# A change to a kernel

A Trainium2 kernel in raw Bass. Each change is traced through the code before it is run; then its result is given, and at the end why.

## The inputs

From the reference program:

~~~python
D_MODEL = 1024
BATCH = 1
SEQ = 512
DEPTH = 1
DEC_BATCH = 8
DEC_SEQ = 4
PAST_LEN = 4096
PAGE_SIZE = 128
D_RNN = D_MODEL
N_LRU_BLOCKS = 16
LRU_BLOCK = D_RNN // N_LRU_BLOCKS
LRU_CONV_W = 4
LRU_C = 8.0
D_CONV = D_MODEL
CONF_CONV_W = 31
N_EXPERTS = 16
N_GROUPS = 4
EXPERTS_PER_GROUP = N_EXPERTS // N_GROUPS
TOP_K = 2
D_EXPERT = D_MODEL // 2
N_IN = 2 * D_RNN + 2 * D_CONV + 2 * D_MODEL
SPLITS = [D_RNN, 2 * D_RNN, 2 * D_RNN + D_CONV, 2 * D_RNN + 2 * D_CONV, 2 * D_RNN + 2 * D_CONV + D_MODEL]
RMS_EPS = 1e-6
LN_EPS = 1e-5
kernel_name = 'hawk_conformer_moe_adaln_step'
~~~

The reference program's inputs, by name, type and shape:

~~~text
x_prompt: float32 [1, 512, 1024]
x_sample: float32 [8, 4, 1024]
state_lru_h: float32 [1, 8, 1024]
state_lru_conv: float32 [1, 8, 3, 1024]
state_conf_conv: float32 [1, 8, 30, 1024]
c_prompt: float32 [1, 1024]
c_sample: float32 [8, 1024]
w_ada: float32 [1, 1024, 6144]
b_ada: float32 [1, 6144]
g_mix: float32 [1, 1024]
g_ffn: float32 [1, 1024]
w_in: float32 [1, 1024, 6144]
b_in: float32 [1, 6144]
lru_conv_w: float32 [1, 4, 1024]
lru_conv_b: float32 [1, 1024]
lru_wa: float32 [1, 16, 64, 64]
lru_ba: float32 [1, 1024]
lru_wx: float32 [1, 16, 64, 64]
lru_bx: float32 [1, 1024]
lru_lambda: float32 [1, 1024]
w_lru_o: float32 [1, 1024, 1024]
conf_conv_w: float32 [1, 31, 1024]
conf_conv_b: float32 [1, 1024]
conf_ln_g: float32 [1, 1024]
conf_ln_b: float32 [1, 1024]
w_conf_o: float32 [1, 1024, 1024]
w_out: float32 [1, 1024, 1024]
w_router: float32 [1024, 16]
b_router: float32 [16]
w_gate: float32 [1, 16, 1024, 512]
w_up: float32 [1, 16, 1024, 512]
w_down: float32 [1, 16, 512, 1024]
g_final: float32 [1024]
~~~

## The kernel

This version passes the check below. Parts that the changes do not touch are left out, as marked.

~~~python
from contextlib import ExitStack
import concourse.bass as bass
from concourse import mybir
F32 = mybir.dt.float32
F32R = mybir.dt.float32r
BF16 = mybir.dt.bfloat16
I32 = mybir.dt.int32
ALU = mybir.AluOpType
ACT = mybir.ActivationFunctionType
AX = mybir.AxisListType.X
P = 128
D = 1024
KC = D // P
TP = 512
NS, TS = 8, 4
TSAMP = NS * TS
T = TP + TSAMP
HALF = T // 2
NSEQ = 1 + NS
TILES = [P, P, P, P, TSAMP]
NT = len(TILES)
GC = 4
GW = GC * P
CT = 32
W3, W30 = 3, 30
# ... lines 26 to 34 left out
MAX_OVER = 2 * T * 4 // (4 * P + 1)
RMS_EPS, LN_EPS = 1e-6, 1e-5
# ... lines 37 to 43 stand in the diff
    s += [("in", G_BC), ("co", 0), ("in", G_BC + 1), ("co", 1)]
    s += [("in", G_BL), ("lo", 0), ("in", G_BL + 1), ("lo", 1)]
    return [(kind, g, c) for kind, g in s for c in range(2)]
def build(nc, a):
    stream = weight_stream()
    split_no, split_at = {}, []
    for n, (kind, g, c) in enumerate(stream):
        if kind in ("in", "lo"):
            split_no[n] = len(split_at)
            split_at.append(n)
    HW = GW // 2
    PIECE = KC * HW
    with ExitStack() as ctx:
        def sb(name, shape, dt=F32):
            return ctx.enter_context(nc.sbuf_tensor(name, shape, dt))
        def sem(name):
            return ctx.enter_context(nc.semaphore(name))
        with ExitStack() as under:
            under.enter_context(nc.sbuf_tensor("raw_place", [P, 2 * PIECE], F32))
            w_hi = under.enter_context(nc.sbuf_tensor("w_hi", [P, 2, KC, HW], F32R))
            w_lo = under.enter_context(nc.sbuf_tensor("w_lo", [P, 2, KC, HW], F32R))
        with ExitStack() as under:
            under.enter_context(nc.sbuf_tensor("unit_raw_place", [P, RAWS * UNIT], F32))
            slot_a = under.enter_context(nc.sbuf_tensor("slot_a", [P, 2, UNIT], F32R))
        ring_a = sb("ring_a", [P, 6 * PIECE])
# ... lines 69 to 72 left out
        region_c = sb("region_c", [P, 13080])
        with ExitStack() as under:
            hm_hi = under.enter_context(nc.sbuf_tensor("hm_hi", [P, KC, T], F32R))
            z_lo = under.enter_context(nc.sbuf_tensor("z_lo", [P, KC, T], F32R))
        with ExitStack() as under:
            under.enter_context(nc.sbuf_tensor("x1_place", [P, 4352 + NT * D], F32))
            xgt_lo = under.enter_context(nc.sbuf_tensor("xgt_lo", [P, KC, P], F32R))
        region_b = sb("region_b", [P, 12288])
        with ExitStack() as under:
            hm_lo = under.enter_context(nc.sbuf_tensor("hm_lo", [P, KC, T], F32R))
        with ExitStack() as under:
            under.enter_context(nc.sbuf_tensor("xg_place", [P, 2 * D], F32))
            xgt_hi = under.enter_context(nc.sbuf_tensor("xgt_hi", [P, KC, P], F32R))
            under.enter_context(nc.sbuf_tensor("act_place", [P, DE], F32))
            act_hi = under.enter_context(nc.sbuf_tensor("act_hi", [P, DE // P, P], F32R))
            under.enter_context(nc.sbuf_tensor("yb_place", [P, 4 * D], F32))
            act_lo = under.enter_context(nc.sbuf_tensor("act_lo", [P, DE // P, P], F32R))
        region_d = sb("region_d", [P, 8704])
        region_e = sb("region_e", [P, 2176])
        def carve(region, at, dims):
            n = 1
            for d in dims:
                n *= d
            v = region[:, at:at + n]
            if len(dims) == 2:
                return v.rearrange("p (a b) -> p a b", a=dims[0])
            if len(dims) == 3:
                return v.rearrange("p (a b c) -> p a b c", a=dims[0], b=dims[1])
# ... lines 101 to 111 stand in the diff
        z = carve(region_c, KC * T, (KC, T))
        u = carve(region_c, 2 * KC * T, (KC, W3 + T))
        merged = carve(region_c, 2 * KC * T, (KC, T))
        hm = carve(region_b, 4352, (KC, T))
        glu = carve(region_b, 4352, (KC, W30 + T))
        glu_s = region_b[:, 8944:8944 + KC * NS * (W30 + TS)].rearrange(
# ... lines 118 to 121 left out
        ln_sq = carve(region_b, 4352, (KC, T))
        dc_sum = carve(region_d, 6528 + 2 * T, (T,))
        tt = carve(region_b, 4352, (GC, T))
        ii = carve(region_b, 4352 + GC * T, (GC, T))
        rec = carve(region_b, 4352 + 2 * GC * T, (GC, T))
        x1 = carve(region_b, 4352, (NT, D))
        gt1_bc = carve(region_b, 0, (2, D))
# ... lines 129 to 137 stand in the diff
        hft = carve(region_d, 2 * D, (2, KC, P))
        xg = [region_d[:, 0:D], region_d[:, D:2 * D], region_e[:, 0:D]]
        xgt = carve(region_d, 2 * D, (KC, P))
        act_g = carve(region_d, 3 * D, (DE,))
# ... lines 142 to 159 left out
        ident = sb("ident", [P, P])
        ones = sb("ones", [P, P])
        tri = sb("tri", [P, P], BF16)
        ones_b = sb("ones_b", [P, P], BF16)
        rt = sb("rt", [P, KC, NVEC])
# ... lines 165 to 171 stand in the diff
        ssq = sb("ssq", [P, NT])
        rstd = sb("rstd", [P, NT])
# ... lines 174 to 181 left out
        valid = sb("valid", [P, NT])
# ... lines 183 to 189 stand in the diff
        acc_scr = nc.dram_tensor("acc_scr", (T + CAP, D), F32, kind="Internal").ap()
        rb = region_b[:, 2 * D:2 * D + 8 * NT * NE].rearrange("p (j t e) -> p j t e", j=8, t=NT)
# ... lines 192 to 218 left out
        ovt = sb("ovt", [P, 1 + MAX_OVER], I32)
        ov4 = sb("ov4", [P, NE])
        ovkey = sb("ovkey", [P, NT])
# ... lines 222 to 228 stand in the diff
        z_hi_ok = sem("z_hi_ok")
        z_lo_ok = sem("z_lo_ok")
# ... lines 231 to 242 stand in the diff
        ov_key = sem("ov_key")
# ... lines 244 to 248 left out
        consts = sem("consts")
# ... lines 250 to 266 stand in the diff
        rms_sqrt = sem("rms_sqrt")
        rstd_ok = sem("rstd_ok")
        x_tr = sem("x_tr")
        xt_dve = sem("xt_dve")
        xt_act = sem("xt_act")
        hm_odd = sem("hm_odd")
        hm_even = sem("hm_even")
        samples_ok = sem("samples_ok")
        pairs = sem("pairs")
# ... lines 276 to 355 left out
        piece_of = {key_n: n for n, key_n in enumerate(stream)}
# ... lines 357 to 359 left out
        work = []
# ... lines 361 to 364 left out
        for h, w in ((0, "co"), (1, "co"), (0, "lo"), (1, "lo")):
            g = (G_BC if w == "co" else G_BL) + h
            for m in range(GC):
# ... lines 368 to 373 left out
                if (h, w, m) == (1, "co", GC - 1):
                    work += [(x, 1, c) for c in range(2) for x in ("r", "i")]
            for m in range(GC):
                work += [(w, h, m)]
                if (h, w, m) == (1, "co", 0):
# ... lines 379 to 385 stand in the diff
                units += [(w, e, c) for w in ("gate", "up") for c in range(2)]
# ... lines 387 to 395 left out
        def last_use(n):
            kind, g, c = stream[n]
            return place[(kind, g, 2 * c + 1)]
        split_after = {}
# ... lines 400 to 407 stand in the diff
            if by_act[n]:
                eng.wait_ge(pair_act, sum(by_act[:n + 1]))
            else:
                eng.wait_ge(pair_dve, n + 1 - sum(by_act[:n + 1]))
        def two(v):
# ... lines 413 to 418 stand in the diff
            def do(self, ins):
                ins.then_inc(self.s, 1)
                self.n += 1
                return ins
            def wait(self):
                self.eng.wait_ge(self.s, self.n)
            def wait_but_one(self):
                self.eng.wait_ge(self.s, self.n - 1)
            def link(self, ins):
                self.do(ins)
                self.wait()
# ... lines 430 to 432 left out
        def _(sp):
            def load(n):
                kind, g, c = stream[n]
                if n >= 2:
                    if n - 2 in split_no:
                        sp.wait_ge(w_lo_ok, split_no[n - 2] + 1)
                    else:
# ... lines 440 to 450 stand in the diff
                for j in range(4):
                    sp.dma_start(bias_t[r][CT * j:CT * j + NSEQ, :], a["b_ada"][:, r * CH + j * GW:r * CH + (j + 1) * GW]
# ... lines 453 to 472 stand in the diff
                                 src[0].rearrange("(c b) i j -> b i c j", b=2)[b]).then_inc(bd_in, 16)
            sp.dma_start(wr[:, :, :], a["w_router"].rearrange("(p k) n -> p k n", p=P)).then_inc(bd_in, 16)
            sp.dma_start(br[:, :], a["b_router"].rearrange("(o n) -> o n", o=1).to_broadcast([P, NE]))\
# ... lines 476 to 491 stand in the diff
            rows_at = piece_of[("in", G_BL, 1)] + 1
            for n in range(10, rows_at):
                load(n)
# ... lines 495 to 499 left out
            sp.dma_start(a["ccp"][0, 0], last_glu[0:W30, :]).then_inc(last_out, 16)
# ... lines 501 to 511 left out
            def spread(dst, j, done):
                src = mod_scr[:, j * D:(j + 1) * D]
                sp.dma_start(dst[:, 0, :], src[0:1, :].to_broadcast([P, D])).then_inc(done, 16)
# ... lines 515 to 520 left out
            sp.dma_start(wo[0], cols(a["w_out"], 0)).then_inc(wo_full[0], 16)
            sp.wait_ge(w_lo_ok, len(split_at))
            sp.dma_start(wo[1], cols(a["w_out"], 1)).then_inc(wo_full[1], 16)
            sp.wait_ge(pairs, place[("in", G_BL + 1, GC - 1)] + 1)
# ... lines 525 to 528 left out
            sp.dma_start(a["hs"][0], last_h[TS:TS * NS + 1:TS, :]).then_inc(hrow_out, 16)
# ... lines 530 to 537 left out
            def load_unit(n):
# ... lines 539 to 543 left out
                else:
                    src = a["w_" + w][0, e].rearrange("(p k) n -> p k n", p=P)[:, 4 * c:4 * c + 4, :]
# ... lines 546 to 569 left out
            for t in range(NT):
                sp.dma_start(ya[0:TILES[t], t, :], acc_scr[t * P:t * P + TILES[t], :]).then_inc(rows_in[t], 16)
            for t in range(NT):
                sp.wait_ge(fin_ok, t + 1)
                dst = a["yp"][0, t * P:(t + 1) * P, :] if t < NT - 1 else a["ys"].rearrange("s t d -> (s t) d")
                sp.dma_start(dst, yo[0:TILES[t], t % 2, :]).then_inc(y_out[t % 2], 16)
# ... lines 576 to 581 left out
        def _(pool):
# ... lines 583 to 586 left out
            ch.wait()
            g.affine_select(out=ident[:, :], in_=ident[:, :], compare_op=ALU.not_equal, fill=1.0,
                            base=0, pattern=[[-1, P]], channel_multiplier=1).then_inc(consts, 1)
            g.affine_select(out=tri[:, :], in_=tri[:, :], compare_op=ALU.is_ge, fill=1.0,
                            base=0, pattern=[[-1, P]], channel_multiplier=1).then_inc(consts, 1)
# ... lines 592 to 600 stand in the diff
            def table(dst, pattern, n, cm=0, base=0):
                r = dst.shape[0]
                ch.link(g.iota(iota_tmp[0:r, 0:n], pattern=pattern, base=base, channel_multiplier=cm))
                ch.link(g.tensor_copy(dst, iota_tmp[0:r, 0:n]))
# ... lines 605 to 614 left out
            ch.link(g.memset(valid[:, :], 0.0))
# ... lines 616 to 622 stand in the diff
            def gate_glu(k):
                n = place[("in", G_CB + k // GC, k % GC)]
                pool.wait_ge(pair_act, sum(by_act[:n + 1]))
                g.tensor_tensor(glu[:, k, W30:], glu[:, k, W30:], sg[:, k % 2, :], ALU.mult).then_inc(conv_ok, 1)
            def split_lo(q):
                pool.wait_ge(w_hi_ok, q + 1)
                g.tensor_tensor(w_lo[:, q % 2], raw[split_at[q] % 2], w_hi[:, q % 2].bitcast(F32), ALU.subtract)\
                 .then_inc(w_lo_ok, 1)
# ... lines 631 to 639 left out
            def add_block(k):
                pool.wait_ge(dc_ok, k + 1)
                if k > 1:
# ... lines 643 to 655 stand in the diff
            split_lo(4)
# ... lines 657 to 713 left out
            g.tensor_copy(tok6[:, :, :, 0:2], tokid[:, :, :].unsqueeze(2).to_broadcast([P, NT, NE, 2])).then_inc(tok_ok, 1)
# ... lines 715 to 747 left out
        @block.scalar
# ... lines 749 to 767 stand in the diff
                act.wait_ge(rows_in[t], 16)
                if t:
                    act.wait_ge(ssq_ok, t)
                s_.activation(junk1[0:n, :], xt[0:n, t, :], ACT.Square, accum_out=ssq[0:n, t:t + 1]).then_inc(ssq_ok, 1)
            act.wait_ge(rms_ask, 1)
            s_.activation(nt1[:, :], ssq[:, :], ACT.Sqrt).then_inc(rms_sqrt, 1)
            act.wait_ge(rstd_ok, 1)
# ... lines 775 to 810 stand in the diff
                kind, g, m = work[n]
                act.wait_ge(pairs, n + 1)
                if kind == "in":
                    k = (g % 2) * GC + m
                    bias = rt[:, k, R_BIN + g // 2:R_BIN + g // 2 + 1]
# ... lines 816 to 848 left out
            def first_taps(k):
# ... lines 850 to 854 left out
                ins = s_.activation(dc[:, k, 0:TP], glu[:, k, 0:TP], ACT.Identity, bias=rt[:, k, R_CB:R_CB + 1],
                                    scale=taps[:, 0:1])
# ... lines 857 to 936 left out
            def y_rows(e):
# ... lines 938 to 942 left out
                s_.activation(yb[:, s, :].rearrange("p (h n) -> p h n", h=2), ps[:, 5:7, :], ACT.Copy,
                              scale=w_slot[:, e:e + 1]).then_inc(y_act, 1)
# ... lines 945 to 972 left out
            with act.If(n_over > 0):
                with act.Fori(0, n_over) as k:
                    act.wait_ge(ov_pe, k * 5 + 3)
                    s_.activation(act_g, ps[:, 0, :], ACT.Silu).then_inc(ov_act, 1)
# ... lines 977 to 986 left out
        @block.tensor
# ... lines 988 to 1074 stand in the diff
            def rows_out(src, cols0, n, done):
                for k in range(KC):
# ... lines 1077 to 1082 stand in the diff
                        pe.wait_ge(w_lo_ok, split_no[f] + 1)
                    else:
                        pe.wait_ge(raw_full[f % 2], 16 * (f // 2 + 1))
                    drained(pe, n - 2)
# ... lines 1087 to 1092 left out
                    ins.then_inc(pairs, 1)
                elif kind in ("r", "i"):
# ... lines 1095 to 1108 stand in the diff
                elif kind == "var":
                    drained(pe, n - 2)
# ... lines 1111 to 1126 stand in the diff
                    rows_out(hlast, 0, 33, 2)
            drained(pe, len(work) - 1)
            drained(pe, len(work) - 2)
            pe.wait_ge(merged_ok, KC)
            def w_out(t):
# ... lines 1132 to 1279 left out
        def _(dve):
# ... lines 1281 to 1293 stand in the diff
            def newton(n, lo, hi):
                r, q, w = rstd[0:n, lo:hi], nt1[0:n, lo:hi], ssq[0:n, lo:hi]
                ch.link(v.reciprocal(r, q))
                ch.link(v.tensor_tensor(q, r, r, ALU.mult))
                ch.link(v.scalar_tensor_tensor(q, q, -0.5, w, ALU.mult, ALU.mult))
# ... lines 1299 to 1324 stand in the diff
                v.tensor_scalar(hm[:, k, 0:TP], hm[:, k, 0:TP], amod[:, k, 0:1], modt[:, k, 0:1], ALU.mult, ALU.add)\
                 .then_inc(hm_even, 1)
            def hm_second(k):
# ... lines 1328 to 1352 stand in the diff
            ch.link(v.reciprocal(y2, y2))
# ... lines 1354 to 1363 left out
            def conformer(k):
# ... lines 1365 to 1379 left out
                ch.wait()
# ... lines 1381 to 1385 left out
                v.tensor_scalar(dc[:, k, TP:], dc[:, k, TP:], rt[:, k, R_CB:R_CB + 1], None, ALU.add).then_inc(dc_ok, 1)
# ... lines 1387 to 1761 left out
            for t in range(NT + 1):
# ... lines 1763 to 1776 left out
                ch.wait()
                if t < NT:
                    v.tensor_tensor(xr, xr, y1, ALU.add).then_inc(fin_dve, 1)
                if t:
# ... lines 1781 to 1783 left out
                    if t >= 3:
# ... lines 1785 to 1794 stand in the diff
    import numpy as _np
# ... lines 1796 to 1798 left out
    arrays, aps = {}, {}
    for name in _INS:
        x = _np.ascontiguousarray(inputs[name])
        arrays[f"in_{name}"] = x
# ... lines 1803 to 1808 stand in the diff
~~~

## The check

Each version is built for the chip and then run in the instruction-level simulator with its race detector on. The run must end, and the outputs must be finite and agree with the reference within bounds. A version can fail by a data race, a semaphore race, a deadlock, NaN or inf, wrong values, a read of memory that it has not written, or a refusal by the build. The simulator fills memory that was never written with NaN and refuses most reads of bytes that still belong to an earlier tile.

## Change 1, to the kernel above

~~~diff
--- before.py
+++ after.py
@@ -37,7 +37,8 @@
 assert MORE == 4
 R_LCONV, R_H0, R_CW, R_LW = 0, 24, 32, 63
 R_CB, R_LNG, R_LNB, R_BA, R_BX, R_LAM, R_GMIX, R_LB, R_BIN = 67, 68, 69, 70, 71, 72, 73, 74, 75
-NVEC = 81
+R_BSH, R_BSC, R_C = 81, 82, 83
+NVEC = 92
 G_U, G_GATE, G_CA, G_CB, G_BL, G_BC = 0, 2, 4, 6, 8, 10
 def weight_stream():
     s = [("in", g) for g in (G_CA, G_CB, G_CA + 1, G_CB + 1, G_U, G_U + 1, G_GATE, G_GATE + 1)]
@@ -101,11 +102,13 @@
             return v
         raw = [carve(ring_a, s * PIECE, (KC, HW)) for s in range(2)]
         CH = 4 * GW
-        ada_w = [ring_a[:, 2 * PIECE + i * CH:2 * PIECE + (i + 1) * CH] for i in range(4)] +\
-            [region_c[:, 5120 + i * CH:5120 + (i + 1) * CH] for i in range(3)] + [region_d[:, D:D + CH]]
+        ada_w = [[carve(x, at, (KC, 2 * P)) for x, at in two_of] for two_of in
+                 (((region_d, 4352), (region_d, 6400)), ((region_c, 5120), (region_c, 7168)),
+                  ((region_c, 9216), (region_b, 8704)), ((region_d, 6400), (region_c, 0)))]
+        strips = region_c[:, 11264:11264 + P]
         ada_b = [region_c[:, KC * T + i * CH:KC * T + (i + 1) * CH] for i in range(2)]
-        bias_t = [region_c[:, 11264:11264 + GW], region_d[:, 4352:4352 + GW], region_d[:, 4352 + GW:4352 + 2 * GW]]
-        mod_r = [region_c[:, 11776:11776 + GW], region_d[:, 5376:5376 + GW], region_d[:, 5376 + GW:5376 + 2 * GW]]
+        bias_t = [None, region_d[:, 4352:4352 + GW], region_d[:, 4352 + GW:4352 + 2 * GW]]
+        mod_r = [None, region_d[:, 5376:5376 + GW], region_d[:, 5376 + GW:5376 + 2 * GW]]
         wo = [carve(region_c, KC * T, (KC, GW)), carve(ring_a, 0, (KC, GW))]
         xt = carve(region_c, 0, (NT, D))
         dc = carve(region_c, 0, (KC, T))
@@ -129,9 +132,6 @@
         g2_bc = carve(region_b, 2 * D, (2, D))
         sh2_bc = carve(region_b, 9472, (2, D))
         last_glu = carve(region_b, 10880, (D,))
-        vec = carve(region_d, 0, (D,))
-        sconf = carve(region_d, 6 * D, (2, D))
-        crow = carve(region_d, 3 * D, (D,))
         xc = carve(region_d, 4352, (GC, T))
         last_u = carve(region_d, 7616, (D,))
         hf = carve(region_d, 0, (2, D))
@@ -165,7 +165,8 @@
         sct = sb("sct", [P, KC, CT])
         gate_w = [sb("wa_bd", [P, KC, P]), sb("wx_bd", [P, KC, P])]
         hlast = sb("hlast", [P, KC, 1 + TSAMP])
-        modt = sb("modt", [P, 2 * KC, NSEQ])
+        modt = sb("modt", [P, KC, NSEQ])
+        amul = sb("amul", [P, 2, NSEQ])
         amod = sb("amod", [P, KC, NSEQ])
         sp4 = sb("sp4", [P, KC])
         spt = sb("spt", [P, 4, KC])
@@ -183,7 +184,7 @@
         wr = sb("wr", [P, KC, NE])
         br = sb("br", [P, NE])
         zero_row = region_e[:, 0:D]
-        iota_tmp = region_d[:, 8192:8192 + P].bitcast(I32)
+        iota_tmp = region_d[:, 8448:8448 + P].bitcast(I32)
         ps = ctx.enter_context(nc.psum_tensor("ps", [P, 8, 512], F32))
         mod_scr = nc.dram_tensor("mod_scr", (NSEQ, 6 * D), F32, kind="Internal").ap()
         hf_scr = nc.dram_tensor("hf_scr", (T, D), F32, kind="Internal").ap()
@@ -222,7 +223,7 @@
         raw_full = [sem(f"raw_full{s}") for s in range(2)]
         w_hi_ok = sem("w_hi_ok")
         w_lo_ok = sem("w_lo_ok")
-        ada_in = [sem(f"ada_in{k}") for k in range(KC)]
+        ada_in = [sem(f"ada_in{b}") for b in range(4)]
         ada_more = [sem(f"ada_more{c}") for c in range(2)]
         ada_k = sem("ada_k")
         wo_full = [sem(f"wo_full{h}") for h in range(2)]
@@ -231,12 +232,12 @@
         hm_hi_ok = sem("hm_hi_ok")
         hm_lo_ok = sem("hm_lo_ok")
         zeroed = sem("zeroed")
-        crow_in = sem("crow_in")
-        vec_in = sem("vec_in")
-        sconf_in = sem("sconf_in")
+        params_in = sem("params_in")
+        states_in = sem("states_in")
+        strips_ok = sem("strips_ok")
         bd_in = sem("bd_in")
         rows_in = [sem(f"rows_in{t}") for t in range(NT)]
-        bias_in = [sem(f"bias_in{r}") for r in range(3)]
+        bias_in = [None] + [sem(f"bias_in{r}") for r in (1, 2)]
         ssq_clear = sem("ssq_clear")
         x1_half = sem("x1_half")
         idx_cp = sem("idx_cp")
@@ -250,17 +251,10 @@
         pool_step = sem("pool_step")
         dve_step = sem("dve_step")
         act_step = sem("act_step")
-        csilu = sem("csilu")
-        c_tr = sem("c_tr")
         sct_ok = sem("sct_ok")
-        vec_tr = sem("vec_tr")
-        rt_ok = sem("rt_ok")
-        sconf_tr = sem("sconf_tr")
-        sconf_ok = sem("sconf_ok")
         ada_ok = sem("ada_ok")
         modt_tr = sem("modt_tr")
         modt_ok = sem("modt_ok")
-        xn_ok = sem("xn_ok")
         xn_dve = sem("xn_dve")
         ssq_ok = sem("ssq_ok")
         rms_ask = sem("rms_ask")
@@ -379,7 +373,8 @@
                     work += [(x, 1, c) for c in range(2, GC) for x in ("r", "i")]
         by_act = [w[0] not in ("co", "lo") for w in work]
         place = {w: n for n, w in enumerate(work)}
-        ada_after = {2 + c: c for c in range(2 * KC)}
+        ada_after = {3 + c: c for c in range(2 * KC)}
+        ada_done = 4 * KC
         units = []
         for e in range(NE + 1):
             if e < NE:
@@ -400,8 +395,10 @@
         for q in range(2, len(split_at)):
             at = max([last_use(split_at[q - 2])] + [last_use(m) for m in range(split_at[q] - 1) if m not in split_no])
             split_after.setdefault(at, []).append(q)
+        def bank(n):
+            return 4 if n == 2 else 2 * (n % 2)
         def pair(n):
-            return ps[:, 2 * (n % 2):2 * (n % 2) + 2, 0:HALF]
+            return ps[:, bank(n):bank(n) + 2, 0:HALF]
         def drained(eng, n):
             if n < 0:
                 return
@@ -413,6 +410,8 @@
             return v.rearrange("p (h t) -> p h t", h=2)
         def seqs(v):
             return v.rearrange("p (s t) -> p s t", s=NS)
+        def x_bank(t):
+            return (0, 2, 4, 0, 2)[t]
         class Chain:
             def __init__(self, eng, s):
                 self.eng, self.s, self.n = eng, s, 0
@@ -440,11 +439,13 @@
                         sp.wait_ge(pairs, last_use(n - 2) + 1)
                 sp.dma_start(raw[n % 2], source[kind][0].rearrange("(k p) n -> p k n", p=P)
                              [:, :, g * GW + c * HW:g * GW + (c + 1) * HW]).then_inc(raw_full[n % 2], 16)
-            def load_ada(k):
-                sp.dma_start(ada_w[k], a["w_ada"][0][k * P:(k + 1) * P, 0:CH]).then_inc(ada_in[k], 16)
+            def load_ada(b):
+                for h in range(2):
+                    sp.dma_start(ada_w[b][h], a["w_ada"][0].rearrange("(k p) n -> p k n", p=P)
+                                 [:, :, h * D + 2 * b * P:h * D + 2 * (b + 1) * P]).then_inc(ada_in[b], 16)
             def load_ada_more(c):
                 r, k = 1 + c // KC, c % KC
-                sp.wait_ge(ada_k, max(KC + c - 1, KC))
+                sp.wait_ge(ada_k, ada_done + max(c - 1, 0))
                 sp.dma_start(ada_b[c % 2], a["w_ada"][0][k * P:(k + 1) * P, r * CH:(r + 1) * CH])\
                   .then_inc(ada_more[c % 2], 16)
             def load_bias(r):
@@ -453,20 +454,21 @@
                                  .to_broadcast([NSEQ, GW])).then_inc(bias_in[r], 16)
             for t in range(NT):
                 sp.dma_start(xt[0:TILES[t], t, :], x_rows(t)).then_inc(rows_in[t], 16)
-            for k in range(6):
-                load_ada(k)
             load(0)
-            load_ada(6)
-            load_ada(7)
-            sp.wait_ge(zeroed, 2)
-            load_bias(0)
+            load_ada(0)
+            load_ada(1)
             load(1)
-            for h in range(2):
-                sp.dma_start(sconf[0:120, h, :], a["state_conf_conv"][0, 4 * h:4 * h + 4]
-                             .rearrange("s j d -> (s j) d")).then_inc(sconf_in, 16)
+            load_ada(2)
+            sp.wait_ge(ada_k, KC)
+            sp.wait_ge(x_tr, 2)
+            load_ada(3)
+            load(2)
+            sp.wait_ge(zeroed, 5)
             for r in (1, 2):
                 load_bias(r)
-            sp.wait_ge(zeroed, 4)
+            sp.wait_ge(ada_k, 3 * KC)
+            sp.dma_start(glu_s, a["conv_states"].rearrange("p (k s t) -> p k s t", k=KC, s=NS)).then_inc(states_in, 16)
+            load(3)
             for w, src in zip(gate_w, (a["lru_wa"], a["lru_wx"])):
                 for b in range(2):
                     sp.dma_start(w[64 * b:64 * b + 64, :, 64 * b:64 * b + 64],
@@ -476,16 +478,16 @@
               .then_inc(bd_in, 16)
             sp.dma_start(a["ccs"][0, :, 0:W30 - TS, :], a["state_conf_conv"][0, :, TS:W30, :])\
               .then_inc(outs_done, 16)
-            sp.wait_ge(zeroed, 5)
             sp.dma_start(acc_scr.rearrange("(t p) d -> p t d", p=96),
                          zero_row[0:96, :].unsqueeze(1).to_broadcast([96, (T + CAP) // 96, D])).then_inc(y_clear, 16)
             sp.wait_ge(x_tr, NT)
             for i in range(KC):
-                load(2 + i)
+                if i >= 2:
+                    load(2 + i)
                 load_ada_more(2 * i)
                 load_ada_more(2 * i + 1)
             def store_mod(r):
-                sp.wait_ge(ada_ok, 1 + r)
+                sp.wait_ge(ada_ok, r)
                 for j in range(4):
                     sp.dma_start(mod_scr[:, r * CH + j * GW:r * CH + (j + 1) * GW], mod_r[r][CT * j:CT * j + NSEQ, :])\
                       .then_inc(mod_store, 16)
@@ -592,9 +594,6 @@
             g.memset(ones_b[:, :], 1.0)
             g.memset(ones[:, :], 1.0).then_inc(consts, 1)
             g.memset(sct[:, :, :], 0.0).then_inc(zeroed, 1)
-            for b in bias_t:
-                ins = g.memset(b, 0.0)
-            ins.then_inc(zeroed, 1)
             for w in gate_w:
                 g.memset(w[:, :, :], 0.0).then_inc(zeroed, 1)
             g.memset(zero_row, 0.0).then_inc(zeroed, 1)
@@ -616,7 +615,7 @@
             ch.link(g.memset(valid[:, 0:NT - 1], 1.0))
             ch.link(g.memset(valid[0:TSAMP, NT - 1:NT], 1.0))
             g.memset(eps_ln[:, :], LN_EPS).then_inc(consts, 1)
-            pool.wait_ge(rt_ok, 1)
+            pool.wait_ge(params_in, 16)
             for k in range(KC):
                 g.tensor_copy(u_s[:, k, :, 0:W3], rt[:, k, R_LCONV:R_LCONV + NS * W3]
                               .rearrange("p (s j) -> p s j", j=W3)).then_inc(us_ok, 1)
@@ -643,13 +642,17 @@
                     pool.wait_ge(dc_summed, k - 1)
                 g.tensor_tensor(dc_sum, dc[:, 0, :] if k == 1 else dc_sum, dc[:, k, :], ALU.add).then_inc(dc_summed, 1)
             split_lo(0)
+            pool.wait_ge(ada_k, KC)
+            for b in bias_t[1:]:
+                ins = g.memset(b, 0.0)
+            ins.then_inc(zeroed, 1)
             split_lo(1)
             pool.wait_ge(hm_lo_ok, KC)
             g.memset(glu[:, :, 0:W30], 0.0).then_inc(conv_new, 1)
             split_lo(2)
             split_lo(3)
             pool.wait_ge(y_clear, 16)
-            pool.wait_ge(sconf_ok, 4)
+            pool.wait_ge(states_in, 16)
             gate_glu(0)
             products(0)
             gate_glu(1)
@@ -749,19 +752,11 @@
         def _(act):
             s_ = nc.scalar
             ch = Chain(act, act_step)
-            s_.dma_start(crow[0:1, :], a["c_prompt"]).then_inc(crow_in, 16)
-            s_.dma_start(crow[1:NSEQ, :], a["c_sample"]).then_inc(crow_in, 16)
-            rows = [(R_LCONV, a["state_lru_conv"][0].rearrange("s j d -> (s j) d")),
-                    (R_H0, a["state_lru_h"][0]), (R_CW, a["conf_conv_w"][0]), (R_LW, a["lru_conv_w"][0]),
-                    (R_CB, a["conf_conv_b"]), (R_LNG, a["conf_ln_g"]), (R_LNB, a["conf_ln_b"]),
-                    (R_BA, a["lru_ba"]), (R_BX, a["lru_bx"]), (R_LAM, a["lru_lambda"]),
-                    (R_GMIX, a["g_mix"]), (R_LB, a["lru_conv_b"]),
-                    (R_BIN, a["b_in"][0].rearrange("(r d) -> r d", d=D))]
-            for r, src in rows:
-                s_.dma_start(vec[r:r + src.shape[0], :], src).then_inc(vec_in, 16)
-            act.wait_ge(crow_in, 32)
-            s_.activation(crow[0:NSEQ, :], crow[0:NSEQ, :], ACT.Silu).then_inc(csilu, 1)
-            junk1 = region_b[:, 8704:8704 + D]
+            s_.dma_start(rt[:, :, :], a["params"].rearrange("p (k r) -> p k r", k=KC)).then_inc(params_in, 16)
+            act.wait_ge(params_in, 16)
+            act.wait_ge(zeroed, 1)
+            s_.activation(sct[:, :, 0:NSEQ], rt[:, :, R_C:R_C + NSEQ], ACT.Silu).then_inc(sct_ok, 1)
+            junk1 = region_b[:, 0:D]
             act.wait_ge(ssq_clear, 1)
             for t in range(NT):
                 n = TILES[t]
@@ -775,36 +770,31 @@
             def xt_copy(t):
                 act.wait_ge(x_tr, t + 1)
                 s_.activation(hm[:, :, t * P:t * P + TILES[t]],
-                              ps[:, 4 + 2 * (t % 2):6 + 2 * (t % 2), :].rearrange("p b (k c) -> p (b k) c", c=P)
+                              ps[:, x_bank(t):x_bank(t) + 2, :].rearrange("p b (k c) -> p (b k) c", c=P)
                               [:, :, 0:TILES[t]], ACT.Copy).then_inc(xt_act, 1)
-            for t in (0, 2, 4):
-                n = TILES[t]
-                s_.activation(xt[0:n, t, :], xt[0:n, t, :], ACT.Copy, scale=rstd[0:n, t:t + 1]).then_inc(xn_ok, 1)
-            for t in (0, 2, 4):
-                xt_copy(t)
             def split_hi(q):
                 n = split_at[q]
                 act.wait_ge(raw_full[n % 2], 16 * (n // 2 + 1))
                 if q >= 2:
                     act.wait_ge(pairs, last_use(split_at[q - 2]) + 1)
-                else:
-                    act.wait_ge(ada_k, 4)
                 s_.activation(w_hi[:, q % 2], raw[n % 2], ACT.Copy).then_inc(w_hi_ok, 1)
             split_hi(0)
-            act.wait_ge(modt_ok, 1)
+            for t in (0, 2, 4):
+                xt_copy(t)
             act.wait_ge(xt_dve, 2)
             act.wait_ge(xt_act, 3)
-            for k in range(KC):
-                if k % 2:
-                    s_.activation(hm[:, k, 0:TP], hm[:, k, 0:TP], ACT.Identity, bias=modt[:, k, 0:1],
-                                  scale=amod[:, k, 0:1]).then_inc(hm_odd, 1)
-                    act.wait_ge(hm_odd, (k + 1) // 2)
-                else:
-                    act.wait_ge(hm_even, k // 2 + 1)
-                if k == 0:
-                    act.wait_ge(samples_ok, 1)
+            for b in range(4):
+                act.wait_ge(modt_ok, b + 1)
+                k = 2 * b + 1
+                s_.activation(hm[:, k, 0:TP], hm[:, k, 0:TP], ACT.Identity, bias=modt[:, k, 0:1],
+                              scale=amod[:, k, 0:1]).then_inc(hm_odd, 1)
+                act.wait_ge(samples_ok, b + 1)
+                act.wait_ge(hm_even, b + 1)
+                s_.activation(hm_hi[:, k - 1, :], hm[:, k - 1, :], ACT.Copy).then_inc(hm_hi_ok, 1)
+                act.wait_ge(hm_odd, b + 1)
                 s_.activation(hm_hi[:, k, :], hm[:, k, :], ACT.Copy).then_inc(hm_hi_ok, 1)
-            split_hi(1)
+                if b == 1:
+                    split_hi(1)
             act.wait_ge(sp_ask, 1)
             s_.activation(spt[:, 1, :], spt[:, 0, :], ACT.Exp, scale=-1.0).then_inc(sp_exp, 1)
             def drain(n):
@@ -988,87 +978,86 @@
         def _(pe):
             mm, tr = nc.tensor.matmul, nc.tensor.transpose
             pe.wait_ge(consts, 3)
-            pe.wait_ge(csilu, 1)
-            for k in range(KC):
-                ins = tr(ps[:, 0, k * NSEQ:(k + 1) * NSEQ], crow[0:NSEQ, k * P:(k + 1) * P], ident[0:NSEQ, 0:NSEQ])
-            ins.then_inc(c_tr, 1)
-            pe.wait_ge(vec_in, 16 * 13)
-            for k in range(KC):
-                ins = tr(ps[:, 1 + k // 4, (k % 4) * NVEC:(k % 4 + 1) * NVEC], vec[0:NVEC, k * P:(k + 1) * P],
-                         ident[0:NVEC, 0:NVEC])
-            ins.then_inc(vec_tr, 1)
-            pe.wait_ge(sct_ok, 1)
-            def ada(bank, k, w):
+            def ada(b_, k, w):
                 for j in range(4):
-                    ins = mm(ps[CT * j:CT * (j + 1), bank, :], sct[:, k, :], w[:, j * GW:(j + 1) * GW],
+                    ins = mm(ps[CT * j:CT * (j + 1), b_, :], sct[:, k, :], w[:, j * GW:(j + 1) * GW],
                              start=(k == 0), stop=(k == KC - 1))
                 ins.then_inc(ada_k, 1)
-            def ada_first(k):
-                pe.wait_ge(ada_in[k], 16)
-                ada(3, k, ada_w[k])
+            def ada_strips(b):
+                pe.wait_ge(ada_in[b], 32)
+                if b:
+                    pe.wait_ge(strips_ok, b)
+                for k in range(KC):
+                    for j in range(4):
+                        ins = mm(ps[CT * j:CT * (j + 1), 6, 0:P], sct[:, k, :],
+                                 ada_w[b][j // 2][:, k, (j % 2) * P:(j % 2 + 1) * P], start=(k == 0), stop=(k == KC - 1))
+                    ins.then_inc(ada_k, 1)
+            def ada_turn(b):
+                pe.wait_ge(strips_ok, b + 1)
+                if b:
+                    pe.wait_ge(modt_ok, b)
+                tr(ps[:, 7, 0:P], strips, ident[:, :]).then_inc(modt_tr, 1)
             def ada_next(c):
                 pe.wait_ge(ada_more[c % 2], 16 * (c // 2 + 1))
                 ada(4 + 2 * (c // KC), c % KC, ada_b[c % 2])
-            xn_order = {0: 1, 2: 2, 4: 3}
             def x_turn(t):
                 n = TILES[t]
-                if t in xn_order:
-                    pe.wait_ge(xn_ok, xn_order[t])
-                else:
-                    pe.wait_ge(xn_dve, (t + 1) // 2)
-                if t >= 2:
-                    if t % 2:
-                        pe.wait_ge(xt_dve, (t - 1) // 2)
-                    else:
-                        pe.wait_ge(xt_act, t // 2)
+                pe.wait_ge(xn_dve, t + 1)
+                if t == 3:
+                    pe.wait_ge(xt_act, 1)
+                if t == 4:
+                    pe.wait_ge(xt_dve, 1)
                 for k in range(KC):
-                    ins = tr(ps[:, 4 + 2 * (t % 2) + k // 4, (k % 4) * P:(k % 4) * P + n],
+                    ins = tr(ps[:, x_bank(t) + k // 4, (k % 4) * P:(k % 4) * P + n],
                              xt[0:n, t, k * P:(k + 1) * P], ident[0:n, 0:n])
                 ins.then_inc(x_tr, 1)
-            ada_first(0)
-            ada_first(1)
-            x_turn(0)
-            ada_first(2)
-            x_turn(1)
-            x_turn(2)
-            ada_first(3)
-            x_turn(3)
-            x_turn(4)
-            for k in range(4, KC):
-                ada_first(k)
-            pe.wait_ge(ada_ok, 1)
-            for k in range(4):
-                ins = tr(ps[:, 0, k * P:(k + 1) * P], mod_r[0][:, k * P:(k + 1) * P], ident[:, :])
-            ins.then_inc(modt_tr, 1)
-            def conv_states():
-                pe.wait_ge(sconf_in, 32)
-                pe.wait_ge(xt_dve, 2)
-                pe.wait_ge(xt_act, 3)
-                for b in range(4):
-                    if b >= 2:
-                        pe.wait_ge(sconf_ok, b - 1)
-                    for j in range(4):
-                        k, h = 2 * b + j // 2, j % 2
-                        ins = tr(ps[:, 5 + 2 * (b % 2), j * 120:(j + 1) * 120], sconf[0:120, h, k * P:(k + 1) * P],
-                                 ident[0:120, 0:120])
-                    ins.then_inc(sconf_tr, 1)
+            def first_part(n, k0, k1):
+                kind, g, m = work[n]
+                q = split_no[piece_of[(kind, g, m // 2)]]
+                pe.wait_ge(w_lo_ok, q + 1)
+                for k in range(k0, k1):
+                    pe.wait_ge(hm_lo_ok, k + 1)
+                    for w, xs in ((w_hi, (hm_hi, hm_lo)), (w_lo, (hm_hi,))):
+                        for x in xs:
+                            for h in range(2):
+                                ins = mm(ps[:, bank(n) + h, 0:HALF], w[:, q % 2, k, (m % 2) * P:(m % 2 + 1) * P],
+                                         x[:, k, h * HALF:(h + 1) * HALF], start=(k == 0 and w is w_hi and x is hm_hi),
+                                         stop=(k == KC - 1 and w is w_lo))
+                if k1 == KC:
+                    ins.then_inc(pairs, 1)
+            for t in range(NT):
+                x_turn(t)
+            pe.wait_ge(sct_ok, 1)
+            ada_strips(0)
+            ada_turn(0)
+            ada_strips(1)
+            ada_turn(1)
+            for b in range(2):
+                for n in range(2):
+                    first_part(n, 2 * b, 2 * b + 2)
+            ada_strips(2)
+            ada_turn(2)
+            first_part(2, 0, 4)
+            ada_strips(3)
+            ada_turn(3)
+            for b in (2, 3):
+                for n in range(3):
+                    first_part(n, 2 * b, 2 * b + 2)
             def chunk(n, w, m, rhs):
                 for k in range(KC):
                     pe.wait_ge(sn_ok, k + 1)
                     for h in range(2):
-                        ins = mm(ps[:, 2 * (n % 2) + h, 0:HALF], w[:, k, m * P:(m + 1) * P],
+                        ins = mm(ps[:, bank(n) + h, 0:HALF], w[:, k, m * P:(m + 1) * P],
                                  rhs[:, k, h * HALF:(h + 1) * HALF], start=(k == 0), stop=(k == KC - 1))
                 return ins
             def chunk_split(n, q, m, x_hi, x_lo):
                 for k in range(KC):
-                    if n == 0:
-                        pe.wait_ge(hm_lo_ok, k + 1)
                     if x_hi is z_hi and k % GC == 0:
                         pe.wait_ge(z_lo_ok, k // GC + 1)
                     for w, xs in ((w_hi, (x_hi, x_lo)), (w_lo, (x_hi,))):
                         for x in xs:
                             for h in range(2):
-                                ins = mm(ps[:, 2 * (n % 2) + h, 0:HALF], w[:, q % 2, k, m * P:(m + 1) * P],
+                                ins = mm(ps[:, bank(n) + h, 0:HALF], w[:, q % 2, k, m * P:(m + 1) * P],
                                          x[:, k, h * HALF:(h + 1) * HALF], start=(k == 0 and w is w_hi and x is x_hi),
                                          stop=(k == KC - 1 and w is w_lo))
                 return ins
@@ -1077,6 +1066,8 @@
                     ins = tr(ps[0:n, 4 + k // 4, (k % 4) * P:(k % 4 + 1) * P], src[:, k, cols0:cols0 + n], ident[:, :])
                 ins.then_inc(last_tr, 1)
             for n, (kind, g, m) in enumerate(work):
+                if n < 3:
+                    continue
                 if kind in ("in", "co", "lo"):
                     f = piece_of[(kind, g, m // 2)]
                     if f in split_no:
@@ -1095,14 +1086,14 @@
                     drained(pe, n - 2)
                     pe.wait_ge(xc_ok, g * GC + m + 1)
                     for h in range(2):
-                        ins = mm(ps[:, 2 * (n % 2) + h, 0:HALF], gate_w[kind == "i"][:, g * GC + m, :],
+                        ins = mm(ps[:, bank(n) + h, 0:HALF], gate_w[kind == "i"][:, g * GC + m, :],
                                  xc[:, m, h * HALF:(h + 1) * HALF], start=True, stop=True)
                     ins.then_inc(pairs, 1)
                 elif kind == "mean":
                     drained(pe, n - 2)
                     pe.wait_ge(dc_summed, KC - 1)
                     for h in range(2):
-                        ins = mm(ps[:, 2 * (n % 2) + h, 0:HALF], ones[:, :], dc_sum[:, h * HALF:(h + 1) * HALF],
+                        ins = mm(ps[:, bank(n) + h, 0:HALF], ones[:, :], dc_sum[:, h * HALF:(h + 1) * HALF],
                                  start=True, stop=True)
                     ins.then_inc(pairs, 1)
                     rows_out(glu, TP, 62, 0)
@@ -1111,16 +1102,16 @@
                     for k in range(KC):
                         pe.wait_ge(sq_ok, k + 1)
                         for h in range(2):
-                            ins = mm(ps[:, 2 * (n % 2) + h, 0:HALF], ones[:, :], ln_sq[:, k, h * HALF:(h + 1) * HALF],
+                            ins = mm(ps[:, bank(n) + h, 0:HALF], ones[:, :], ln_sq[:, k, h * HALF:(h + 1) * HALF],
                                      start=(k == 0), stop=(k == KC - 1))
                     ins.then_inc(pairs, 1)
                     pe.wait_ge(last_sb, 1)
                     rows_out(u, TP, 35, 1)
                 if (kind, g, m) == ("in", G_U, GC - 1):
                     pe.wait_ge(bd_in, 16 * 6)
-                if n == 1:
-                    conv_states()
                 if n in ada_after:
+                    if n == 3:
+                        drained(pe, 2)
                     ada_next(ada_after[n])
                 if (kind, g, m) == ("lo", 0, 0):
                     pe.wait_ge(last_sb, 2)
@@ -1281,13 +1272,6 @@
             v = nc.vector
             ch = Chain(dve, dve_step)
             v.memset(ssq[:, :], 1.0).then_inc(ssq_clear, 1)
-            dve.wait_ge(c_tr, 1)
-            dve.wait_ge(zeroed, 1)
-            v.tensor_copy(sct[:, :, 0:NSEQ], ps[:, 0, 0:KC * NSEQ].rearrange("p (k s) -> p k s", k=KC)).then_inc(sct_ok, 1)
-            dve.wait_ge(vec_tr, 1)
-            ch.link(v.tensor_copy(rt[:, 0:4, :], ps[:, 1, 0:4 * NVEC].rearrange("p (k r) -> p k r", k=4)))
-            v.tensor_copy(rt[:, 4:8, :], ps[:, 2, 0:4 * NVEC].rearrange("p (k r) -> p k r", k=4)).then_inc(rt_ok, 1)
-            dve.wait_ge(rt_ok, 1)
             dve.wait_ge(ssq_ok, NT)
             v.tensor_scalar(ssq[:, :], ssq[:, :], 1.0 / D, RMS_EPS, ALU.mult, ALU.add).then_inc(rms_ask, 1)
             dve.wait_ge(rms_sqrt, 1)
@@ -1299,26 +1283,17 @@
                 return v.scalar_tensor_tensor(r, q, 1.5, r, ALU.add, ALU.mult)
             newton(P, 0, NT).then_inc(rstd_ok, 1)
             dve.wait_ge(rstd_ok, 1)
-            for t in (1, 3):
-                v.tensor_scalar(xt[:, t, :], xt[:, t, :], rstd[:, t:t + 1], None, ALU.mult).then_inc(xn_dve, 1)
+            for t in range(NT):
+                n = TILES[t]
+                v.tensor_scalar(xt[0:n, t, :], xt[0:n, t, :], rstd[0:n, t:t + 1], None, ALU.mult).then_inc(xn_dve, 1)
             for t in (1, 3):
                 dve.wait_ge(x_tr, t + 1)
-                v.tensor_copy(hm[:, :, t * P:(t + 1) * P], ps[:, 6:8, :].rearrange("p b (k c) -> p (b k) c", c=P))\
-                 .then_inc(xt_dve, 1)
+                v.tensor_copy(hm[:, :, t * P:(t + 1) * P], ps[:, x_bank(t):x_bank(t) + 2, :]
+                              .rearrange("p b (k c) -> p (b k) c", c=P)).then_inc(xt_dve, 1)
             def mod_finish(r):
-                dve.wait_ge(ada_k, KC * (r + 1))
+                dve.wait_ge(ada_k, ada_done + KC * r)
                 dve.wait_ge(bias_in[r], 16 * 4)
-                v.tensor_tensor(mod_r[r], ps[:, (3, 4, 6)[r], :], bias_t[r], ALU.add).then_inc(ada_ok, 1)
-            mod_finish(0)
-            dve.wait_ge(modt_tr, 1)
-            ch.link(v.tensor_copy(modt[:, :, :].rearrange("p (q k) s -> p q k s", q=4),
-                                  ps[:, 0, :].rearrange("p (k q s) -> p q k s", k=4, q=4)[:, :, :, 0:NSEQ]))
-            ins = v.scalar_tensor_tensor(amod[:, :, :], modt[:, KC:, :], 1.0,
-                                         rt[:, :, R_GMIX:R_GMIX + 1].to_broadcast([P, KC, NSEQ]), ALU.add, ALU.mult)
-            ins.then_inc(modt_ok, 1)
-            dve.wait_ge(modt_ok, 1)
-            dve.wait_ge(xt_act, 3)
-            dve.wait_ge(xt_dve, 2)
+                v.tensor_tensor(mod_r[r], ps[:, (0, 4, 6)[r], :], bias_t[r], ALU.add).then_inc(ada_ok, 1)
             def per_step(x):
                 return x.unsqueeze(3).to_broadcast([P, x.shape[1], NS, TS])
             def hm_scale(k):
@@ -1328,25 +1303,36 @@
                 dve.wait_ge(hm_hi_ok, k + 1)
                 v.tensor_tensor(hm_lo[:, k, :], hm[:, k, :], hm_hi[:, k, :].bitcast(F32), ALU.subtract)\
                  .then_inc(hm_lo_ok, 1)
-            samples = hm[:, :, TP:].rearrange("p k (s t) -> p k s t", s=NS)
-            ch.do(v.tensor_tensor(samples, samples, per_step(amod[:, :, 1:]), ALU.mult))
-            hm_scale(0)
-            ch.wait()
-            v.tensor_tensor(samples, samples, per_step(modt[:, 0:KC, 1:]), ALU.add).then_inc(samples_ok, 1)
-            for k in range(KC):
-                if k % 2 == 0 and k + 2 < KC:
-                    hm_scale(k + 2)
-                hm_second(k)
+            def modulation(b):
+                dve.wait_ge(ada_k, KC * (b + 1))
+                v.tensor_copy(strips, ps[:, 6, 0:P]).then_inc(strips_ok, 1)
+                ks = slice(2 * b, 2 * b + 2)
+                def row(x):
+                    return rt[:, ks, x:x + 1].to_broadcast([P, 2, NSEQ])
+                dve.wait_ge(modt_tr, b + 1)
+                turned = ps[:, 7, 0:P].rearrange("p (j s) -> p j s", s=CT)
+                ch.do(v.tensor_tensor(modt[:, ks, :], turned[:, 0:2, 0:NSEQ], row(R_BSH), ALU.add))
+                ch.link(v.scalar_tensor_tensor(amul[:, :, :], turned[:, 2:4, 0:NSEQ], 1.0, row(R_BSC), ALU.add, ALU.add))
+                v.tensor_tensor(amod[:, ks, :], amul[:, :, :], row(R_GMIX), ALU.mult).then_inc(modt_ok, 1)
+            dve.wait_ge(params_in, 16)
+            for b in range(4):
+                modulation(b)
+                dve.wait_ge(modt_ok, b + 1)
+                if b == 0:
+                    dve.wait_ge(xt_act, 3)
+                    dve.wait_ge(xt_dve, 2)
+                ks = slice(2 * b, 2 * b + 2)
+                samples = hm[:, ks, TP:].rearrange("p k (s t) -> p k s t", s=NS)
+                ch.do(v.tensor_tensor(samples, samples, per_step(amod[:, ks, 1:]), ALU.mult))
+                hm_scale(2 * b)
+                ch.wait()
+                v.tensor_tensor(samples, samples, per_step(modt[:, ks, 1:]), ALU.add).then_inc(samples_ok, 1)
+                for k in (2 * b, 2 * b + 1):
+                    hm_second(k)
             lam = rt[:, :, R_LAM]
             ch.link(v.tensor_scalar(spt[:, 0, :], lam, -1.0, None, ALU.mult))
             v.tensor_tensor(spt[:, 0, :], spt[:, 0, :], lam, ALU.max).then_inc(sp_ask, 1)
             ch.link(v.tensor_copy(spt[:, 3, :], lam))
-            for b in range(4):
-                dve.wait_ge(sconf_tr, b + 1)
-                for k in range(2):
-                    ins = v.tensor_copy(glu_s[:, 2 * b + k, :, 0:W30],
-                                        ps[:, 5 + 2 * (b % 2), k * 240:(k + 1) * 240].rearrange("p (s j) -> p s j", s=NS))
-                ins.then_inc(sconf_ok, 1)
             dve.wait_ge(sp_exp, 1)
             e_, y_, y2, acc = spt[:, 1, :], spt[:, 0, :], spt[:, 2, :], sp4[:, :]
             ch.link(v.tensor_scalar(y2, e_, 2.0, None, ALU.add))
@@ -1785,10 +1771,9 @@
                         dve.wait_ge(y_out[(t - 1) % 2], 16 * ((t - 1) // 2))
                     v.scalar_tensor_tensor(yo[0:n_, (t - 1) % 2, :], x1[0:n_, t - 1, :], rstd[0:n_, t - 1:t],
                                            gfin_bc[0:n_, :], ALU.mult, ALU.mult).then_inc(fin_ok, 1)
-_INS = ['x_prompt', 'x_sample', 'state_lru_h', 'state_lru_conv', 'state_conf_conv', 'c_prompt', 'c_sample',
-        'w_ada', 'b_ada', 'g_mix', 'g_ffn', 'w_in', 'b_in', 'lru_conv_w', 'lru_conv_b', 'lru_wa', 'lru_ba',
-        'lru_wx', 'lru_bx', 'lru_lambda', 'w_lru_o', 'conf_conv_w', 'conf_conv_b', 'conf_ln_g', 'conf_ln_b',
-        'w_conf_o', 'w_out', 'w_router', 'b_router', 'w_gate', 'w_up', 'w_down', 'g_final']
+_ROWS = ['state_lru_conv', 'state_lru_h', 'conf_conv_w', 'lru_conv_w', 'conf_conv_b', 'conf_ln_g', 'conf_ln_b',
+         'lru_ba', 'lru_bx', 'lru_lambda', 'g_mix', 'lru_conv_b', 'b_in']
+_INS = ['x_prompt', 'x_sample', 'state_conf_conv', 'w_ada', 'b_ada', 'g_ffn', 'w_in', 'lru_wa', 'lru_wx', 'w_lru_o', 'w_conf_o', 'w_out', 'w_router', 'b_router', 'w_gate', 'w_up', 'w_down', 'g_final']
 _OUTS = [('yp', (1, 512, 1024)), ('ys', (8, 4, 1024)), ('hp', (1, 1, 1024)), ('lcp', (1, 1, 3, 1024)),
          ('ccp', (1, 1, 30, 1024)), ('hs', (1, 8, 1024)), ('lcs', (1, 8, 3, 1024)), ('ccs', (1, 8, 30, 1024))]
 def kernel(**inputs):
@@ -1803,6 +1788,15 @@
         aps[name] = nc.dram_tensor(f"in_{name}", x.shape, mybir.dt.from_np(x.dtype), kind="ExternalInput").ap()
     for name, shape in _OUTS:
         aps[name] = nc.dram_tensor(f"out_{name}", shape, F32, kind="ExternalOutput").ap()
+    def feed(name, x):
+        arrays[f"in_{name}"] = x = _np.ascontiguousarray(x)
+        aps[name] = nc.dram_tensor(f"in_{name}", x.shape, mybir.dt.from_np(x.dtype), kind="ExternalInput").ap()
+    rows = [_np.reshape(inputs[name], (-1, D)) for name in _ROWS]
+    rows += [_np.reshape(inputs["b_ada"], (-1, D))[0:2], _np.reshape(inputs["c_prompt"], (-1, D)),
+             _np.reshape(inputs["c_sample"], (-1, D))]
+    feed("params", _np.concatenate(rows).reshape(NVEC, KC, P).transpose(2, 1, 0).reshape(P, KC * NVEC))
+    states = _np.reshape(inputs["state_conf_conv"], (NS, W30, KC, P)).transpose(3, 2, 0, 1)
+    feed("conv_states", _np.pad(states, ((0, 0), (0, 0), (0, 0), (0, TS))).reshape(P, KC * NS * (W30 + TS)))
     build(nc, aps)
     r = _run(nc, [arrays], core_ids=[0])
     return tuple(r.results[0][f"out_{name}"] for name, _ in _OUTS)
~~~

### Trace

1. Hunks in order.
   - NVEC goes 81 to 92, with rows R_BSH, R_BSC and R_C.
   - `ada_w` becomes four pairs of [8, 256] pieces; `strips` is new; `bias_t[0]` and `mod_r[0]` go.
   - `vec`, `sconf` and `crow` go. `modt` shrinks, `amul` is new, `iota_tmp` moves to 8448.
   - Semaphores change: `ada_in` x4, `params_in`, `states_in`, `strips_ok`.
   - `ada_after` starts at 3 and `ada_done` is 32. `bank(n)` gives n=2 bank 4; `x_bank` is new.
   - SP load order changes, and `glu_s` comes by DMA. Pool clears the biases later.
   - ACT loads `rt` and computes `sct`; `junk1` moves to region_b 0.
   - PE interleaves strips with `first_part`. DVE gains `modulation(b)`. The host packs `params` and `conv_states`.

2. Row packing. Do the host rows meet the R_ constants? They run 24+8+31+4, then seven single rows (67 to 73, g_mix at 73), lru_conv_b at 74 and b_in at 75..80. b_ada[0:2] gives 81 and 82, and c gives 83..91. The total is 92. `reshape(NVEC, KC, P).transpose(2,1,0)` gives p, k, r, as the load expects. The states give p, k, s, 30 padded to 34, which is 2176 per partition. Both agree.

3. Addresses. `hm_hi` and `z_lo` are allocated just before region_b at the same place, so `hm_hi` is region_b 0..4352. `hm_lo` is region_d 0..4352. The pieces are:
   - ada_w[0]: region_d 4352..8448.
   - ada_w[1]: region_c 5120..9216.
   - ada_w[2]: region_c 9216..11264 and region_b 8704..10752.
   - ada_w[3]: region_d 6400..8448 and region_c 0..2048.

   `xt` ends at region_c 5120, `strips` is 11264..11392, `hm` ends at region_b 8704, and `iota_tmp` starts at 8448. The three early loads therefore overlap no printed early tenant.

4. Could ada_w[3] overwrite live data? SP waits `ada_k >= 8`, so strips(0) has read region_d 6400. It also waits `x_tr >= 2`, so xt[0] and xt[1] are transposed, and their Square and scale came earlier through `xn_dve`. `hm_hi` is elsewhere. This closes.

5. `glu_s` at 8944..11120 overlaps ada_w[2][1]. SP has `sp.wait_ge(ada_k, 3 * KC)`, which is after strips(2). Readers: Pool waits `states_in, 16` before `gate_glu(0)`, whose increment is `conv_ok`. The printed gate precedes every product; the body of `conformer` is left out. The glu pad clear waits `hm_lo_ok, KC`, and its last columns, 8370..8400, miss 8944.

6. Bias tiles at region_d 4352..5376. Pool waits `ada_k, KC` before clearing them, so ada_w[0][0] is free. The `zeroed` increments are sct 1, gates 2 and 3, zero_row 4, biases 5. SP waits 5 before `load_bias` and the gate loads, and `zero_row` is covered too. ACT waits 1 before the `sct` write, and the sct memset is the first increment.

7. PSUM for x. Tiles use banks 0-1, 2-3, 4-5, 0-1, 2-3. x_turn(3) waits `xt_act, 1` (tile 0 copied) and x_turn(4) waits `xt_dve, 1` (tile 1 copied). Can `first_part` reach banks 0..5 before the last copies? Its `hm_lo_ok` wait follows DVE's waits on `xt_act, 3` and `xt_dve, 2`, so no.

8. Strips. For k=0..7, four matmuls write bank 6 in quadrants j=0..3. The start flag clears bank times quadrant as the Trainium skill's PSUM page states, so the four groups stay apart. j=0,1 take the shift columns and j=2,3 the scale columns. After the turn, column 32j+s holds them, so `turned[:, 0:2]` is shift for channels 2b and 2b+1, and `turned[:, 2:4]` is scale. amul = scale+1+bias, then times g_mix. The values match the former formula.

9. Reuse of banks 6 and 7. strips(b) waits `strips_ok, b`. ada_turn(b) waits `strips_ok, b+1` and `modt_ok, b`. DVE rewrites `strips` only after its earlier `modt_tr` wait. `modt` and `amul` are covered by `ch.link`, and `modt_ok` is waited on the same engine, so the same-engine read after write is closed.

10. `hm` updates for b=0: DVE scales samples 0 and 1 and scales chunk 0, waits, then adds with `samples_ok` 1. ACT does chunk 1 after `modt_ok` 1, then waits `samples_ok` 1, `hm_even` 1 and `hm_odd` 1. For b=3 every target is 4. `hm_second(k)` waits `hm_hi_ok, k+1`; ACT writes in order k-1, k, giving 1..8.

11. Interleaved groups. n=0 holds banks 0-1, n=1 banks 2-3 and n=2 banks 4-5. Each bank has one open group, with one start at k=0 and a stop at k=7. `pairs` increments come in order 0, 1, 2. The loop skips n<3. n=3 waits drain 1; n=4 waits drain 2, which as an ACT count includes n=0. `ada_next(0)` writes bank 4 after `drained(pe, 2)`. ada_next(8) writes bank 6 after the last strip copy. This leaves no bank conflict.

12. Deadlock across startup:
   - PE x turns need `xn_dve` and the copies. ACT runs split_hi(0) first, needing only load(0), which SP issues unconditionally.
   - strips 0 to 2 are loaded without waits. load_ada(3) needs strips 0. load(2) needs w_lo_ok 1, and Pool does split_lo(0) before its ada_k wait.
   - `first_part(0..1, k<4)` needs b=0 and 1 of DVE and ACT, whose strips came before. `first_part(2)` needs w_lo_ok 2: ACT runs split_hi(1) at b==1, before waiting modt_ok 3. No cycle.
   - strips(3) has its data issued before SP's zeroed and ada_k 24 waits. load(3) needs w_lo_ok 2, which is reached.

13. Steady state: `load_ada_more` waits 32, 32, 33, 34. ada_next(0) and (1) run at n=3 and 4, which with weights taken in stream order use pieces 1 and 2, already loaded. load(4) follows and needs split 2, free after pairs 2. `ada_b` at region_c 4352..8448 follows `x_tr, NT` and ada_k 32. The places of `mod_finish` calls are left out. Its targets are 40 and 48, met after n=10 and n=18. `ada_ok` is now r, and `store_mod` waits r.

14. Space: `rt` gains 352 bytes, `modt` loses 288 and `amul` adds 72, so the sizes of these tensors grow by 136 bytes a partition. The total cannot be formed because allocations are left out. New operands are float32 and legal, and no Pool instruction among them touches PSUM.

15. Forecast: no printed fault remains. The riskiest new access is the ada_w[3] load into region_c 0 and region_d 6400, closed by the waits `ada_k, KC` and `x_tr, 2`. Residual doubt lies in the unseen `mod_finish` places, unseen buffers such as `u_s`, and the unseen space total. The version is expected to pass.

Verdict before the run: it passes the check (chance of passing: 83 in 100).

### Result

The version passed the check. It also gave the right result on a Trainium2 chip.

## Why change 1 passed

A near version failed with a data race:

~~~text
RaceCondition: Single-core race (core 0)
WRITE(region_d) without proper synchronization with prior op WRITE(region_d) which is Pool instruction #49, but this WRITE is only synchronized with Pool instructions through #48. The current op is SDMA packets on HWDGE queue of SP (qSPDynamicHW) engines 0,1,2,3,4,5,6,7,8 (#16 on engine 0).
Prior Instruction I-571 :  PL Memset wait:S[ada_k]>=8 out=[dt.float32@region_d_set+4352:[[8704, 128], [1, 512]]] mode=Const constant=0 
[cut]
~~~

From that version to this one:

~~~diff
--- before.py
+++ after.py
@@ -464,5 +464,5 @@
             load_ada(3)
             load(2)
-            sp.wait_ge(zeroed, 4)
+            sp.wait_ge(zeroed, 5)
             for r in (1, 2):
                 load_bias(r)
~~~

The easiest break was in the bias tiles. `bias_t[1]` and `bias_t[2]` occupy region_d 4352..5376, the same bytes as the start of `ada_w[0][0]`. Pool can therefore clear them only after `pool.wait_ge(ada_k, KC)`, and SP must wait for that late clear before `load_bias`.

By the code, Pool's `zeroed` increments are: sct 1, the two `gate_w` memsets 2 and 3, `zero_row` 4, and the bias pair 5. Only `sp.wait_ge(zeroed, 5)` covers the pair; its single increment sits on the second, last memset.

The near version waited for 4, which `zero_row` already gives. The message names the result: a DMA on SP's queue writes region_d, while the prior write is Pool's Memset with `wait:S[ada_k]>=8` at `region_d_set+4352`, 512 wide. That is the `bias_t[1]` clear, and the DMA is likely one of `load_bias(1)`. SP was ordered only through Pool #48, likely `split_lo(0)`, whose `w_lo_ok` increment `load(2)` awaits just before.

The rule comes from the message: a write must be ordered after the prior write of the same bytes. An uncovered clear could also land after the bias rows and zero them (not run on a chip). The passing version gave right results in the simulator and on the chip.

The trace in hindsight. The forecast was right. Step 6 decided it: it counted `zeroed` to 5 and placed the bias clear behind `ada_k` 8 and ahead of `load_bias`. Step 15 named the `ada_w[3]` load as the riskiest access instead; the near run shows the margin at the bias tiles.

Step 14 is false in "New operands are float32": `first_part` takes `w_hi`, `w_lo`, `hm_hi` and `hm_lo`, all declared F32R. Its 136 bytes recount correctly as 352 - 288 + 72.

Step 5 rested on the left-out conformer body, step 13 on the left-out work order and `mod_finish` places, and step 14 on unseen allocations. The pass settles those doubts for this version. Step 1 listed the move of `junk1` to region_b 0, but no later step checked it; the place is on `hm_hi`'s bytes, and ACT writes both.

To carry over. When a clear moves later because its bytes now hold other data first, recount every increment of the shared semaphore and check that the wait before the refilling DMA reaches the moved clear's own increment.
